# A change to a kernel

A Trainium2 kernel in Tile. Each change is traced through the code before it is run; then its result is given, and at the end why.

## The inputs

From the reference program:

~~~python
D_MODEL = 1024
BATCH = 1
SEQ = 1024
DEPTH = 1
DEC_BATCH = 8
DEC_SEQ = 4
PAST_LEN = 8192
PAGE_SIZE = 128
MLSTM_WIDTH = D_MODEL // 2
MLSTM_HEADS = 4
MLSTM_DH = MLSTM_WIDTH // MLSTM_HEADS
MLSTM_CHUNK = 64
SGU_WIDTH = D_MODEL // 4
SGU_HEADS = 4
SGU_DH = SGU_WIDTH // SGU_HEADS
SGU_CHUNK = 128
POOL_WIDTH = D_MODEL - MLSTM_WIDTH - SGU_WIDTH
POOL_WINDOWS = (2, 4, 8, 16)
POOL_GROUPS = len(POOL_WINDOWS)
POOL_DG = POOL_WIDTH // POOL_GROUPS
POOL_BUF = max(POOL_WINDOWS) - 1
PEER_HEADS = 8
PEER_NKEYS = 128
PEER_EXPERTS = PEER_NKEYS ** 2
PEER_TOPK = 16
PEER_DQ = 256
PEER_DK = PEER_DQ // 2
PEER_BLOCK = 128
ALPHA = (2 * DEPTH) ** 0.25
BETA = (8 * DEPTH) ** -0.25
LN_EPS = 1e-5
IN_COLS = 4 * MLSTM_WIDTH + 2 * MLSTM_HEADS + 2 * SGU_WIDTH + POOL_WIDTH
IN_SPLITS = [int(s) for s in np.cumsum([MLSTM_WIDTH] * 4 + [2 * MLSTM_HEADS] + [SGU_WIDTH] * 2 + [POOL_WIDTH])[:-1]]
kernel_name = 'hymba_mlstm_sgu_pool_peer_deepnorm_step'
~~~

The reference program's inputs, by name, type and shape:

~~~text
x_prompt: float32 [1, 1024, 1024]
x_sample: float32 [8, 4, 1024]
state_mlstm_C: float32 [1, 8, 4, 128, 128]
state_mlstm_n: float32 [1, 8, 4, 128]
state_mlstm_m: float32 [1, 8, 4]
state_pool: float32 [1, 8, 15, 256]
c_prompt: float32 [1, 1024]
c_sample: float32 [8, 1024]
w_ada: float32 [1, 1024, 6144]
b_ada: float32 [1, 6144]
w_in: float32 [1, 1024, 2824]
b_gate: float32 [1, 8]
mh_g: float32 [1, 512]
sgu_g: float32 [1, 256]
sgu_b: float32 [1, 256]
w_s: float32 [1, 4, 128, 128]
b_s: float32 [1, 4, 128]
w_pool: float32 [1, 4, 64, 64]
pool_scale: float32 [1, 256]
w_o: float32 [1, 1024, 1024]
ln1_g: float32 [1, 1024]
ln1_b: float32 [1, 1024]
w_pq: float32 [1, 1024, 2048]
peer_keys: float32 [1, 8, 2, 128, 128]
peer_u: float32 [1, 16384, 1024]
peer_v: float32 [1, 16384, 1024]
ln2_g: float32 [1, 1024]
ln2_b: float32 [1, 1024]
~~~

## The kernel

This version passes the check below. Parts that the changes do not touch are left out, as marked.

~~~python
from contextlib import ExitStack
import concourse.bass as bass
import concourse.tile as tile
from concourse import mybir
from concourse._compat import with_exitstack
F32 = mybir.dt.float32
F16 = mybir.dt.float16
BF16 = mybir.dt.bfloat16
I32 = mybir.dt.int32
U32 = mybir.dt.uint32
U16 = mybir.dt.uint16
AF = mybir.ActivationFunctionType
ALU = mybir.AluOpType
AX = mybir.AxisListType
P = 128
D = 1024
KD = D // P
NT = 8
NS = 32
NB = 8
H = 4
DH = 128
EPS = 1e-5
# ... lines 24 to 50 stand in the diff
NCAND = sum(n for _, n in CANDS)
def _cand_blocks():
# ... lines 53 to 63 left out
def kernel_body(ctx: ExitStack, tc: tile.TileContext, A, O):
    nc = tc.nc
    mm, tr = nc.tensor.matmul, nc.tensor.transpose
    V, S = nc.vector, nc.scalar
    small = ctx.enter_context(tc.tile_pool(name="small", bufs=1))
    dram = ctx.enter_context(tc.tile_pool(name="dram", bufs=1, space=bass.MemoryType.DRAM))
    psum = ctx.enter_context(tc.tile_pool(name="psum", bufs=1, space=bass.MemoryType.PSUM))
    class Scope:
        def __init__(self, name, side=None):
            self.cm = tc.tile_pool(name=name, bufs=1, side=side)
            self.pool = self.cm.__enter__()
        def close(self):
            self.cm.__exit__(None, None, None)
        def tile(self, name, shape, dtype=F32, bufs=1, tag=None):
            return self.pool.tile(list(shape), dtype, name=name, tag=tag or name, bufs=bufs)
    cur = {"front": Scope("front"), "proj": Scope("proj"), "rows": Scope("rows", "right")}
    def fin(name, n=D):
        if "fin" in cur:
            return cur["fin"].tile(name, (P, n), F32, BUFS[n], f"fin{n}")
        return xslab(name, (P, n)) if n == D else stream(name, (P, n))
    def run(*parts):
        busy = [0.0, 0.0, 0.0]
        parts = [[0.0, i, g, None] for i, g in enumerate(parts)]
        now = 0.0
        late = False
        while parts:
            if "late" in ready and not late:
# ... lines 91 to 97 stand in the diff
            now = p[0]
            ahead = AHEAD.get(p[2].__name__, 0)
            tc.cur_priority -= ahead
            c = next(p[2], "end")
            tc.cur_priority += ahead
            if c == "end":
                parts.remove(p)
            elif c[0] == "wait":
                p[3] = c[1]
            else:
                end = now
                for e in range(3):
                    if c[e]:
                        busy[e] = max(busy[e], now) + c[e]
                        end = max(end, busy[e])
                p[0] += (end - now) * next(w for k, w in reversed(PHASES) if k is None or k in ready).get(p[2].__name__, 1.0)
    def xslab(name, shape=(P, D), dtype=F32):
        return cur["front"].tile(name, shape, dtype, BUFS["x"], "x")
    def slab(name, shape=(P, D), dtype=F32):
        return cur["front"].tile(name, shape, dtype, BUFS["s"], "s")
    def stream(name, shape=(P, D)):
        return cur["front"].tile(name, shape, F32, BUFS["ws"], "ws")
    def half(name, shape=(P, 528), dtype=F32):
        return cur["front"].tile(name, shape, dtype, BUFS["h"], "h")
    W = {}
    def bank(name, shape=(P, 512)):
        return psum.tile(list(shape), F32, name=name, tag="f", bufs=5)
    def keep(name, shape, dtype=F32, bufs=1):
        return small.tile(list(shape), dtype, name=name, tag=name, bufs=bufs)
    def work(name, shape, dtype=F32, bufs=1):
        return cur["front"].tile(name, shape, dtype, bufs)
    def load(name, src, dtype=F32, alloc=None):
        t = (alloc or work)(name, src.shape, dtype)
        nc.sync.dma_start(t, src)
        return t
    ada_d = dram.tile([9, 6 * D], F32, name="ada_d")
# ... lines 134 to 139 stand in the diff
    SH2, G1, SC2, G2 = 2048, 3072, 4096, 5120
    cT = half("cT", (P, KD, 32))
    nc.sync.dma_start(cT, A["cT"])
    ident = load("ident", A["ident"], alloc=keep)
    ce = half("ce", (P, KD, 32))
    S.activation(ce, cT, AF.Exp, scale=-1.0)
    V.tensor_scalar(ce, ce, 1.0, None, op0=ALU.add)
# ... lines 147 to 150 left out
    held = {}
    def g_ada(bi):
        cols = [c0 + e for c0 in ((0, 1024), (3072, 2048), (4096, 5120))[bi] for e in (0, 512)]
        ps = bank("ps_ada")
        ab = held[bi] = stream("adab", (P, 512))
# ... lines 156 to 202 left out
                u = cur["proj"].tile("w", (P, kk, w), F32, BUFS["w"])
# ... lines 204 to 206 left out
            u = cur["proj"].tile("w", (P, 2, kk, w), F16, BUFS["w"])
# ... lines 208 to 219 left out
        ps = ((0, 0),) if len(w) == 1 else ((0, 0), (0, 1), (1, 0))
# ... lines 221 to 226 left out
    C = {}
    def load_consts():
        W["g"] = load("w_g", A["w_g"])
        for nm in ("bgT", "cmask", "cmask_s", "id4", "mhgT", "mneg_s", "keep_s", "bmask_s"):
# ... lines 231 to 236 left out
    def load_mix_consts():
        mt = cur["proj"].tile
        C["band"] = load("band", A["band0"], alloc=mt)
        for nm in ("bandp", "band_s", "bandb_s", "psT", "wpool", "wsT", "wsT_s"):
            C[nm] = load(nm, A[nm], alloc=mt)
        for nm in ("sgu_g", "sgu_b"):
            C[nm] = mt(nm, [P, 256])
            nc.sync.dma_start(C[nm], A[nm].to_broadcast([P, 256]))
        for nm, n in (("wsT", P), ("wsT_s", NS)):
            nc.gpsimd.affine_select(out=C[nm], in_=C[nm], pattern=[[0, 4], [1, n]], compare_op=ALU.is_ge, fill=0.0,
                                    base=0, channel_multiplier=-1)
        for nm, n in (("bs", P), ("bs_s", NS)):
            b = C[nm] = mt(nm, [P, 2, n])
            for e in range(2):
                for c in range(2):
                    nc.sync.dma_start(b[64 * e:64 * e + 64, c, :], A[nm][2 * c + e:2 * c + e + 1, :].to_broadcast([64, n]))
# ... lines 253 to 257 left out
    ready = set()
    X_ = {}
    def modulated(t):
        n = NS if t == NT else P
        X = xslab("X", (P, KD, n))
        if t < NT:
            nc.sync.dma_start(X, A["xT"][t])
            for k in range(KD):
                S.activation(X[:, k, :], X[:, k, :], AF.Identity, scale=adaT[:, k % 4, 2 + k // 4, 0:1],
                             bias=adaT[:, k % 4, k // 4, 0:1])
        else:
            nc.sync.dma_start(X, A["xT_s"])
            for k in range(KD):
                x3 = X[:, k, :].rearrange("p (b i) -> p b i", b=NB)
                for a, op in ((1, ALU.mult), (0, ALU.add)):
                    V.tensor_tensor(out=x3, in0=x3,
                                    in1=adaT[:, k % 4, 2 * a + k // 4, 1:9].unsqueeze(2).to_broadcast([P, NB, 4]), op=op)
        pg = bank("pg", (P, 8))
        for k in range(KD):
# ... lines 277 to 284 stand in the diff
    def rstd_of(mv, n, g, eps=EPS):
        v = mv[:n, :, 1]
# ... lines 287 to 289 left out
        V.tensor_scalar(ve, v, eps, None, op0=ALU.add)
        V.tensor_scalar(y.bitcast(I32), ve.bitcast(I32), 1, None, op0=ALU.arith_shift_right)
        V.tensor_scalar(y.bitcast(I32), y.bitcast(I32), -1.0, float(0x5F3759DF), op0=ALU.mult, op1=ALU.add)
        for i in range(3):
            V.tensor_mul(y2, y, y)
            V.tensor_mul(y2, y2, ve)
            V.tensor_scalar(y2, y2, -0.5, 1.5, op0=ALU.mult, op1=ALU.add)
            V.tensor_mul(v if i == 2 else y, y, y2)
    def heads(a):
# ... lines 299 to 305 stand in the diff
        if j < 2:
            for h in range(H):
                product(bh[:, h, :n], t, w, slice(h * P, h * P + P))
            S.activation(dh[:, :, :n], bh[:, :, :n], AF.Copy, scale=f * DH ** -0.5 if j == 0 else f)
        else:
            product(b[:n], t, w)
# ... lines 312 to 318 stand in the diff
                d3 = d[:n, 0:512]
                S.activation(d3, b[:n], AF.Exp, scale=-f)
                S.activation(d3, d3, AF.Ln, bias=1.0)
                S.activation(d3, d3, AF.Exp, scale=-1.0)
        if t == 0:
            held[j, "qkvo"] = d
        elif j < 2:
# ... lines 326 to 345 stand in the diff
            for j, d in enumerate((qT, kT)):
                nc.sync.dma_start(heads(d[:, 0:512])[:, :, :n], heads(qkvo_d[t, :, j, :])[:, :, :n])
            V.memset(VT[:n, :, 128:129], 1.0)
            nc.sync.dma_start(VT[:n, :, 0:128], heads(qkvo_d[t, :n, 2, :]))
        qT, kT = (heads(d[:, 0:512]) for d in (qT, kT))
# ... lines 351 to 355 left out
        R = work("rows", [4, 6, P], bufs=1)
# ... lines 357 to 361 left out
        S.activation(t0, t0, AF.Exp, scale=-1.0)
        S.activation(t0, t0, AF.Ln, bias=1.0)
        V.scalar_tensor_tensor(out=lf, in0=lf, scalar=0.0, in1=t0, op0=ALU.min, op1=ALU.subtract)
        yield 1.8, 0.3, 0.5 * MB
        kb = C["keep_s"] if smp else C["ones"]
        V.tensor_tensor_scan(out=rb, data0=kb[:, :n], data1=lf, initial=0.0, op0=ALU.mult, op1=ALU.add)
# ... lines 368 to 387 left out
        V.tensor_tensor(out=seg(RT[:, 2, :n]), in0=mpb, in1=seg(rm), op=ALU.subtract)
        S.activation(RT[:, 2, :n], RT[:, 2, :n], AF.Exp)
        V.tensor_tensor(out=seg(RT[:, 1, :n]), in0=seg(RT[:, 0, :n]), in1=mend.to_broadcast([4, nb, L]), op=ALU.subtract)
        S.activation(RT[:, 1, :n], RT[:, 1, :n], AF.Exp)
        dec = work("dec", [4, nb] if smp else [4, 1], bufs=1) if not smp else work("dec_s", [4, nb])
        V.tensor_tensor(out=dec.unsqueeze(2), in0=mp.unsqueeze(2), in1=mend, op=ALU.subtract)
        S.activation(dec, dec, AF.Exp)
        mn = work("m_s" if smp else "m", [4, nb], bufs=2)
        V.tensor_tensor(out=mn.unsqueeze(2), in0=seg(rb)[:, :, L - 1:L], in1=mend, op=ALU.add)
        m_prev[t + 1] = mn
        dg = work("dg_s" if smp else "dg", [4, 4, nb], bufs=1)
        V.tensor_tensor(out=dg, in0=dec.unsqueeze(1).to_broadcast([4, 4, nb]),
                        in1=C["id4"].unsqueeze(2).to_broadcast([4, 4, nb]), op=ALU.mult)
# ... lines 401 to 409 left out
        TT = work("TT", [P, 4, 4], bufs=2)
# ... lines 411 to 426 left out
        pK = bank("pK", (P, H, P))
# ... lines 428 to 435 stand in the diff
            pi = bank("pi", (P, 2, 129))
            for j in range(2):
                mm(pi[:n, j, :], lhsT=WP[:n, 2 * hh + j, :n], rhs=VT[:n, 2 * hh + j, 0:129], start=True, stop=True)
# ... lines 439 to 442 left out
        else:
# ... lines 444 to 457 left out
            for hh in range(2):
# ... lines 459 to 462 left out
                for j in range(2):
                    h = 2 * hh + j
                    V.scalar_tensor_tensor(out=Cst[:, h, 0:129], in0=Cst[:, h, 0:129], scalar=dc[:, h:h + 1],
                                           in1=pc[:, j, :], op0=ALU.mult, op1=ALU.add)
# ... lines 467 to 483 stand in the diff
        for h in range(H):
# ... lines 485 to 501 stand in the diff
        if t == 0:
# ... lines 503 to 505 left out
        return half("YA", (P, 4, P)) if h == 0 else heads(cur["proj"].tile("out", (P, 512), F32, 2))
    def y_done(t, h, Y):
        n = NS if t == NT else P
        if t > 0:
            nc.sync.dma_start(ycat_d[t, :, 4 * h:4 * h + 4, :n], Y[:, :, :n])
        ready.add(("y", t, h))
# ... lines 512 to 524 stand in the diff
        mv = keep("mv", [P, 4, 2], bufs=2)
        for g in range(4):
            V.bn_stats(st[:n, g, :], pv4[:, g, :])
        for g in range(4):
# ... lines 529 to 536 stand in the diff
        if smp:
# ... lines 538 to 570 left out
        Y = y_tile(t, 1)
        pb = bank("pb", (P, 2, P))
        ws = C["wsT_s"] if smp else C["wsT"]
# ... lines 574 to 579 left out
        py = bank("py", (P, 2, P))
# ... lines 581 to 584 left out
        V.tensor_tensor(out=Y[:, 2:4, :n], in0=py[:, :, :n], in1=C["psT"].unsqueeze(2).to_broadcast([P, 2, n]), op=ALU.mult)
# ... lines 586 to 592 left out
        mm(pd, lhsT=C["ones"], rhs=dg.rearrange("p h b -> p (h b)"), start=True, stop=True)
# ... lines 594 to 619 left out
        V.tensor_tensor(out=nq.rearrange("p h (b i) -> p h b i", b=NB),
                        in0=qT[:, :, :n].rearrange("p h (b i) -> p h b i", b=NB),
                        in1=nT.unsqueeze(3).to_broadcast([P, H, NB, 4]), op=ALU.mult)
# ... lines 623 to 638 left out
    def bc_row(name, col, t, alloc=slab, n=D):
        s = alloc(name)
        if t < NT:
            nc.sync.dma_start(s[:, 0:n], ada_d[0:1, col:col + n].to_broadcast([P, n]))
        else:
            for i in range(4):
                nc.sync.dma_start(s[i:NS:4, 0:n], ada_d[1:9, col:col + n])
        return s
# ... lines 647 to 652 left out
    rank = keep("rank16", [P, 3, 16, 16], F16)
    for e in range(3):
# ... lines 655 to 668 stand in the diff
        for t in ts:
            for h in range(2):
                yield from wait(("y", t, h))
# ... lines 672 to 674 left out
        for e in range(2):
            for t in ts:
                py[t, e] = bank("py")
            for k in range(0, KD, 2):
                w = stream("wo", (P, 2, 512))
                nc.sync.dma_start(w, A["w_o"][k * P:(k + 2) * P, e * 512:e * 512 + 512].rearrange("(k p) c -> p k c", p=P))
                for t in ts:
                    for j in range(2):
                        mm(py[t, e][:ns[t]], lhsT=Y_[t][:, k + j, :ns[t]], rhs=w[:, j, :], start=(k + j == 0),
                           stop=(k + j == KD - 1))
                yield 1.72 * len(ts), 0, 0.5 * MB
# ... lines 686 to 692 stand in the diff
            n = ns[t]
            x = slab("x")
# ... lines 695 to 699 left out
            if t < NT:
                x2T = X2[t] = slab("x2T", (P, KD, P))
                for e in range(2):
                    pt = bank("pt", (P, 4, P))
                    for j in range(4):
                        k = 4 * e + j
                        tr(pt[:, j, :], z[t][:, k * P:(k + 1) * P], ident)
                        S.activation(x2T[:, k, :], pt[:, j, :], AF.Identity, scale=GB[:, 0, k:k + 1], bias=GB[:, 1, k:k + 1])
# ... lines 708 to 719 stand in the diff
                    pt = bank("pt", (P, 4, P))
# ... lines 721 to 725 left out
    def g_route(ts, early=False):
# ... lines 727 to 770 left out
    def g_choice(ts, early=False):
# ... lines 772 to 802 left out
        V.tensor_tensor(out=DI[:, :, 1:16], in0=TF[:, :, 1:16], in1=TF[:, :, 0:15], op=ALU.subtract)
# ... lines 804 to 817 left out
        V.tensor_tensor(out=G, in0=PV, in1=PV[:, :, 0:1].to_broadcast([n, nh, 16]), op=ALU.subtract)
# ... lines 819 to 827 left out
        V.tensor_tensor(out=GE, in0=over(PF[:, 0]), in1=steps(0), op=ALU.is_ge)
        V.tensor_tensor(out=OF, in0=GE, in1=steps(1), op=ALU.mult)
        V.tensor_tensor(out=PR[:, 0:8:2], in0=PR[:, 0:8:2], in1=GE, op=ALU.mult)
        total(OF)
        yield 0, 2.8, 0
        V.tensor_tensor(out=PF[:, 1], in0=PF[:, 0], in1=OF[:, :, 0, :], op=ALU.subtract)
        V.tensor_tensor(out=GE, in0=over(PF[:, 1]), in1=steps(2), op=ALU.is_ge)
        V.tensor_tensor(out=PR[:, 1:8:2], in0=PR[:, 1:8:2], in1=GE, op=ALU.mult)
        total(PR)
        V.scalar_tensor_tensor(out=IF, in0=PR[:, 0:8:2, 0, :], scalar=float(P), in1=PR[:, 1:8:2, 0, :], op0=ALU.mult,
                               op1=ALU.add)
# ... lines 839 to 841 left out
    scale = keep("scale", [P, 4])
# ... lines 843 to 845 left out
        S.activation(t, t, AF.Abs, scale=32.0)
        S.activation(u, u, AF.Abs)
        V.tensor_add(t, t, u)
        V.tensor_reduce(out=scale[:, 0:1], in_=t, axis=AX.X, op=ALU.max)
        e = scale[:, 0:1].bitcast(I32)
        V.tensor_scalar(e, e, 0x7F800000, None, op0=ALU.bitwise_and)
# ... lines 852 to 858 left out
    def g_x_split(i, t):
        x2T = X2[t]
        d = slab("xs", (P, 2, KD, P), F16)
# ... lines 862 to 867 stand in the diff
        if "rep" not in C:
            C["rep"] = sc.tile("rep", [P, P, BB], F16)
            V.tensor_copy(C["rep"], iota16.unsqueeze(2).to_broadcast([P, P, BB]))
        IF, G = (top[t][2][:, e].rearrange("p h j -> p (h j)") for e in range(2))
        pt = bank("ptg", (P, 2, P))
# ... lines 873 to 879 left out
        fl = sc.tile("fl", [P, P], F32, 2)
        V.tensor_copy(fx[:, 0:2, :], ix)
        V.tensor_scalar(fx[:, 2, :], pt[:, 1, :], SG_, None, op0=ALU.mult)
        V.scalar_tensor_tensor(out=fx[:, 3, :], in0=pt[:, 1, :], scalar=SG_, in1=fx[:, 2, :], op0=ALU.mult,
                               op1=ALU.subtract)
        V.tensor_copy(fl, fx[:, 3, :])
        yield 0.4, 1.0, 0
# ... lines 887 to 901 stand in the diff
                    for e in range(2):
                        mm(pg[:, j, :], lhsT=ab[:, 0, :, t4 + j], rhs=ab[:, 1 + e, :, t4 + j], start=(e == 0), stop=(e == 1))
                t0 = b * BB % TB + t4
                for e in range(2):
                    S.activation(gs[e][:, :, t0:t0 + 4].rearrange("p c t -> p t c"), pg[:, :, 64 * e:64 * e + 64], AF.Copy)
                yield 0.6, 1.1, 0.4 * MB
# ... lines 908 to 931 stand in the diff
                V.scalar_tensor_tensor(out=us[:, 1], in0=u, scalar=SU, in1=us[:, 0], op0=ALU.mult, op1=ALU.subtract)
        pv3 = A["peer_v"].rearrange("(a b) d -> a b d", b=P)
# ... lines 934 to 939 left out
        def sp_v(x):
            if x in VR:
                v = VR.pop(x)
# ... lines 943 to 959 stand in the diff
                                   op1=ALU.mult)
# ... lines 961 to 983 left out
                E[i] = cur["fin"].tile(f"e{i}", (P, D))
# ... lines 985 to 989 left out
        def end(i):
# ... lines 991 to 999 stand in the diff
        ng = nch // GROUP
# ... lines 1001 to 1014 left out
        nv = 0
        last = None
        for j, op in enumerate(ops):
            if last:
                (coef if last[0] == "s" else acc)(*last[1:])
                if last[:3] == ("o", ng - 1, 1):
# ... lines 1021 to 1031 stand in the diff
                sp_v(nv)
                ld_v(nv + 2)
                nv += 1
# ... lines 1035 to 1041 stand in the diff
    fold = load("fold", A["fold"], alloc=keep)
    it32 = half("iota128", (P, P))
# ... lines 1044 to 1052 left out
        s = cur["rows"].tile("row", (P, D), F32, NROW)
# ... lines 1054 to 1056 left out
    def u_items(t):
# ... lines 1058 to 1060 left out
        x2 = cur["rows"].tile("x2u", [P, D])
# ... lines 1062 to 1071 left out
        def step(k):
            if not smp and k % 16 == 0:
# ... lines 1074 to 1080 stand in the diff
            yield lambda k=k: step(k)
        def finish():
# ... lines 1083 to 1100 left out
    def v_items(t):
        smp = t == NT
        cT_, iT = coef[t]
        pv = [psum.tile([P, 512], F32, name=f"acc{e}", tag=f"acc{e}", bufs=1) for e in range(2)]
        nj = 8 if smp else 32
        hold = {}
        for j in range(nj):
            for q in range(4):
                def step(j=j, q=q):
# ... lines 1110 to 1121 left out
                    def use():
                        for e in range(2):
                            mm(pv[e][32 * q:32 * q + 32, :], lhsT=l, rhs=s[:, e * 512:e * 512 + 512], start=(j == 0),
                               stop=(j == nj - 1), skip_group_check=True)
                    return use
                yield step
        def finish():
# ... lines 1129 to 1141 stand in the diff
                    mm(b[:NS], lhsT=fold, rhs=fs[e], start=True, stop=True)
                    src.append(b)
# ... lines 1144 to 1149 left out
    R = {}
    def load_rows():
        for nm in ("g2", "ln1_g", "ln1_b", "ln2_g", "ln2_b"):
            R[nm] = cur["fin"].tile("r_" + nm, (P, D))
            nc.sync.dma_start(R[nm], (ada_d[0:1, G2:G2 + D] if nm == "g2" else A[nm]).to_broadcast([P, D]))
    def alpha_x1(x, n):
        V.scalar_tensor_tensor(out=x[:n], in0=x[:n], scalar=ALPHA, in1=R["ln1_g"][:n], op0=ALU.mult, op1=ALU.mult)
        V.scalar_tensor_tensor(out=x[:n], in0=R["ln1_b"][:n], scalar=ALPHA, in1=x[:n], op0=ALU.mult, op1=ALU.add)
    ahead = {}
    def g_ahead(t):
# ... lines 1160 to 1162 left out
        ahead[t] = x, bc_row("g2s", G2, t, lambda nm: cur["fin"].tile(nm, (P, D))) if t == NT else R["g2"]
        yield
        yield
        alpha_x1(x, n)
# ... lines 1167 to 1193 stand in the diff
            V.scalar_tensor_tensor(out=x1[:n], in0=x1[:n], scalar=ALPHA, in1=r[:n], op0=ALU.mult, op1=ALU.mult)
            V.tensor_add(z[:n, c], z[:n, c], x1[:n])
# ... lines 1196 to 1198 left out
        for e in range(2):
            c = slice(e * 512, e * 512 + 512)
            r = par_row("ln2_g", c)
            V.tensor_mul(z[:n, c], z[:n, c], r[:n])
            r = par_row("ln2_b", c)
# ... lines 1204 to 1212 stand in the diff
        cur["build"] = Scope("build")
        ready.add("build")
# ... lines 1215 to 1220 stand in the diff
        cur["build"].close()
        cur["front"].close()
        cur["dense"] = Scope("dense")
        cur["fin"] = Scope("fin")
        cur["front"] = Scope("late")
        ready.add("late")
        BUFS["ws"] = 2
        BUFS["s"] = 5
        BUFS["t"] = 2
        dense = g_dense(cur["dense"])
        while "last" not in ready:
            yield next(dense)
        flush(0)
        cur["front"].close()
# ... lines 1235 to 1245 stand in the diff
            for t in ts:
                if j == 0:
# ... lines 1248 to 1255 left out
    def g_even():
        for t in range(0, NT + 1, 2):
            yield from g_rec(t)
    def g_odd():
        for t in range(1, NT, 2):
            yield from g_rec(t)
    def g_gates():
        yield from wait("build")
        for i, t in enumerate(DENSE):
            yield from wait(("routed", t))
# ... lines 1266 to 1272 stand in the diff
    def g_mixed():
        yield from wait(("ada", 2))
        before = None
        for ts in FRONT:
            if before:
                yield from wait(("routing", before[0]))
            yield from g_mix(ts)
            ready.add(("mixed", ts[0]))
            before = ts
        yield from wait("late")
        for ts in BACK:
            yield from g_mix(ts)
            ready.add(("mixed", ts[0]))
            yield from wait(("routed", ts[-1]))
    def g_routed():
        for ts in FRONT + BACK:
            yield from wait(("mixed", ts[0]))
            ready.add(("routing", ts[0]))
            yield from g_route(ts, early=(ts[0] == 0))
    def g_chosen():
        for ts in list(FRONT) + list(BACK):
            yield from wait(("scored", ts[0]))
            yield from g_choice(ts, early=(ts[0] == 0))
            if ts == FRONT[-1]:
# ... lines 1297 to 1308 stand in the diff
        nu = nv = iu = iv = 0
        soon = iter(())
        done = []
        while todo or us or vs or done:
            if us is None and todo and (todo[0], 0) in ready and len(done) < 2:
                t = todo.pop(0)
                us, iu = list(u_items(t)), 0
                nu = len(us) - 1
            if vs is None and done:
                vs, iv = list(v_items(done[0])), 0
                nv = len(vs) - 1
# ... lines 1320 to 1341 stand in the diff
                if R and iv >= nv - 24 and iv % 4 == 0:
# ... lines 1343 to 1349 stand in the diff
                yield from wait(need or (todo[0], 0))
# ... lines 1351 to 1358 stand in the diff
_OUTS = {
# ... lines 1360 to 1430 left out
def kernel(**inputs):
# ... lines 1432 to 1434 left out
    nc = bacc.Bacc("TRN2", target_bir_lowering=False, num_devices=1)
# ... lines 1436 to 1442 stand in the diff
    Cp = o["C_p"]
# ... lines 1444 to 1452 left out
~~~

## The check

Each version is built for the chip and then run in the instruction-level simulator with its race detector on. The run must end, and the outputs must be finite and agree with the reference within bounds. A version can fail by a data race, a semaphore race, a deadlock, NaN or inf, wrong values, a read of memory that it has not written, or a refusal by the build. The simulator fills memory that was never written with NaN and refuses most reads of bytes that still belong to an earlier tile. Tile gives a tile its slot at its first write; tiles of one tag take their slots in the order in which the code first writes them, while other ready work may be reordered; a deadlock over slots is found when the kernel is built. The race detector takes semaphore waits and drains, with what follows from them, as order. Queue order serves between TensorE's matmuls and transposes, except in the row-tile case below; on another engine it does not order a compute instruction's write after an earlier compute instruction's read, whatever the distance. It also counts as data races, when nothing orders them, two engines on one PSUM bank and 32-partition quadrant, reads included; two matmuls from different row tiles of one tiling mode into one bank and quadrant; and two Pool instructions in which different Q7 cores both read or both write the same 16 partitions, the cores being counted from each operand's start partition. A wait on an engine's compute instruction covers its earlier compute instructions. Most reads of SBUF or PSUM bytes last written under another tensor's name are refused, padding included.

## Change 1, to the kernel above

~~~diff
--- before.py
+++ after.py
@@ -24,27 +24,34 @@
 ALPHA = 2.0 ** 0.25
 FAR = 1.0e4
 LOW = -3.0e38
-BUFS = {"ws": 3, "x": 2, "s": 6, "h": 8, "w": 3, "t": 4, D: 1, D // 2: 2}
+BUFS = {"ws": 5, "x": 2, "s": 6, "h": 8, "w": 3, "t": 4, D: 1, D // 2: 2}
 LAG = 4
-AHEAD = {}
-AHEAD_U, AHEAD_V, AHEAD_F = 0, 0, 4000
+AHEAD = {"g_mixed": 1000, "g_routed": 1000, "g_even": 1000, "g_odd": 1000}
+SPLIT = 1
+COND = "ada", 0
+EARLY = "proj", "gate"
+LATE = 0
+HOLD = {}
+AHEAD_S, AHEAD_U, AHEAD_V, AHEAD_F = 2000, 2000, 2000, 4000
+NORM, NORM4, KWA, MHA = 0, 0, 0, 0
 PHASES = (
-    (None, {"g_main": 1.0, "g_even": 0.7, "g_odd": 0.7, "g_mixed": 0.5, "g_routed": 0.5, "g_gather": 0.7}),
+    (None, {"g_main": 0.96, "g_even": 0.72, "g_odd": 0.72, "g_mixed": 0.5, "g_routed": 0.5, "g_gather": 0.66}),
     (("routed", 0), {"g_main": 1.0, "g_even": 0.6, "g_odd": 0.6, "g_mixed": 0.6, "g_routed": 0.6, "g_gather": 0.5}),
     ("build", {"g_gates": 0.7, "g_even": 0.5, "g_odd": 0.5, "g_mixed": 0.5, "g_routed": 0.5, "g_gather": 0.7}),
     ("late", {"g_gather": 0.8}),
 )
-NROW = 7
+NROW = 5
 MB = 2.78
-GATHERED = (0, 1, 6, 7, NT)
-DENSE = (2, 3, 4, 5)
-PASSES = [0, 1], [2, 3, 4, 5, 6, 7, 8]
-FRONT = [0, 1], [2, 3], [4, 5], [6]
-BACK = [7, NT],
+GATHERED = (0,5,6,7,NT)
+DENSE = (1,2,3,4)
+PASSES = [0],[1,2,3,4,5,6,7,8]
+FRONT = [0],[1,2],[5],[3,4]
+BACK = [6,7],[NT]
 ND = len(DENSE) * P
 TB = 32
 BB = 16
 NL = 6
+PRE = [4 * g + 3 for g in range(32)]
 GROUP = 4
 SW, SU, SV, SG_, SC = 2.0 ** 8, 2.0 ** 8, 2.0 ** 6, 2.0 ** 12, 0.25
 CANDS = [(j, 16 // (j + 1)) for j in range(16)]
@@ -91,7 +98,7 @@
                 late = True
                 now = max(busy)
                 for x in parts:
-                    x[0] = now
+                    x[0] = now if x[2].__name__ == "g_gather" else now + LATE
             p = min(x for x in parts if x[3] is None or x[3] in ready)
             if p[3] is not None:
                 p[0], p[3] = max(p[0], now), None
@@ -134,6 +141,7 @@
     ycat_d = dram.tile([NT + 1, P, KD, P], F32, name="ycat_d")
     G_d = dram.tile([ND // TB, P, P, TB], F32, name="G_d")
     qkvo_d = dram.tile([NT + 1, P, 4, 512], F32, name="qkvo_d")
+    sd_d = dram.tile([max(len(PRE), 1), P, ND], F32, name="sd_d")
     xd_d = dram.tile([len(DENSE), P, 2, KD, P], F16, name="xd_d")
     x1_d = dram.tile([NT + 1, P, D], F32, name="x1_d")
     x2_d = dram.tile([NT + 1, P, D], F32, name="x2_d")
@@ -277,8 +285,8 @@
             mm(pg[:n, :], lhsT=X[:, k, :n], rhs=W["g"][:, k, :], start=(k == 0), stop=(k == KD - 1))
         S.activation(gates[:n, t, :], pg[:n, :], AF.Copy)
         X_[t] = [X]
-        if t not in PASSES[0]:
-            d = cur["proj"].tile(f"X{t}", (P, 2, KD, n), F16)
+        if SPLIT or t not in PASSES[0]:
+            d = cur["proj"].tile(f"X{t if t > 1 else 6 + t}", (P, 2, KD, n), F16)
             X_[t] = [d[:, 0], d[:, 1]]
             S.activation(d[:, 0], X, AF.Copy)
             V.tensor_sub(d[:, 1], X, d[:, 0])
@@ -299,7 +307,7 @@
         return a.rearrange("p (h c) -> p h c", h=H)
     def g_proj(t, j, w):
         n = NS if t == NT else P
-        f = 1.0 if t in PASSES[0] else 1.0 / SW
+        f = 1.0 / SW if SPLIT or t not in PASSES[0] else 1.0
         d = half("QKVO"[j]) if t == 0 else cur["proj"].tile("out", (P, 512), F32, 2)
         b = bank("pj")
         dh, bh = heads(d[:, 0:512]), heads(b)
@@ -312,7 +320,7 @@
             if j == 2 and t == 0:
                 d4 = heads(d)
                 V.memset(d4[:, :, 128:129], 1.0)
-                S.activation(d4[:, :, 0:128], bh, AF.Copy)
+                S.activation(d4[:, :, 0:128], bh, AF.Copy, scale=f)
             elif j == 2:
                 S.activation(d[:n], b[:n], AF.Copy, scale=f)
             else:
@@ -326,20 +334,20 @@
             nc.sync.dma_start(heads(qkvo_d[t, :, j, :])[:, :, :n], dh[:, :, :n])
         else:
             nc.sync.dma_start(qkvo_d[t, :n, j, :], d[:n])
-        if j == 3:
-            ready.add(("proj", t))
-        yield 6.9 if t in PASSES[0] else 5.2, 0, 0.25 * MB
+        if j >= 2:
+            ready.add((("proj", "gate")[j - 2], t))
+        yield 5.2 if SPLIT or t not in PASSES[0] else 6.9, 0, 0.25 * MB
     gates = work("gates", [P, NT + 1, 8])
     def g_rec(t):
         if t > 0:
             yield from wait(("state", t - 1))
-        yield from wait(("proj", t))
+        yield from wait((EARLY[t > 1], t))
         smp = t == NT
         n = NS if smp else P
         nb = NB if smp else 1
         L = n // nb
         if t == 0:
-            qT, kT, VT, SG = (held.pop((j, "qkvo")) for j in range(4))
+            qT, kT, VT = (held.pop((j, "qkvo")) for j in range(3))
             VT = heads(VT)
         else:
             qT, kT, VT = half("Q"), half("K"), half("VT", (P, H, 132))
@@ -428,8 +436,12 @@
         for h in range(H):
             tr(pK[:n, h, :], kT[:, h, :n], ident)
         KW = half("KW", (P, 512))
-        V.tensor_tensor(out=KW[:n, :].rearrange("p (h d) -> p h d", h=H), in0=pK[:n],
-                        in1=TT[:n, 1, :].unsqueeze(2).to_broadcast([n, H, P]), op=ALU.mult)
+        if KWA:
+            for h in range(H):
+                S.activation(KW[:n, h * P:h * P + P], pK[:n, h], AF.Copy, scale=TT[:n, 1, h:h + 1])
+        else:
+            V.tensor_tensor(out=KW[:n, :].rearrange("p (h d) -> p h d", h=H), in0=pK[:n],
+                            in1=TT[:n, 1, :].unsqueeze(2).to_broadcast([n, H, P]), op=ALU.mult)
         yield 0.9, 0.6, 0
         HN = half("HN", (P, H, 132))
         for hh in range(2):
@@ -467,17 +479,18 @@
             if t == NT - 1:
                 nc.sync.dma_start(O["C_p"], Cst[:, :, 0:129])
             yield 0.9, 0.9, 0
+        ready.add(("state", t))
+        yield from wait(("gate", t))
         if t > 0:
             SG = half("SG")
             nc.sync.dma_start(SG[:n, 0:512], qkvo_d[t, :n, 3, :])
+        else:
+            SG = held.pop((3, "qkvo"))
         SG = SG[:n, 0:512]
-        ready.add(("state", t))
         dn = work("dn", [P, 4], bufs=1)
         V.scalar_tensor_tensor(out=dn[:n], in0=HN[:n, :, 128], scalar=-1.0, in1=TT[:n, 3, :], op0=ALU.mult, op1=ALU.max)
         V.tensor_tensor(out=dn[:n], in0=dn[:n], in1=HN[:n, :, 128], op=ALU.max)
         V.reciprocal(dn[:n], dn[:n])
-        V.tensor_tensor(out=HN[:n, :, 0:128], in0=HN[:n, :, 0:128], in1=dn[:n].unsqueeze(2).to_broadcast([n, H, 128]),
-                        op=ALU.mult)
         yield 0, 1.2, 0
         st = keep("st", [P, 4, 6], bufs=2)
         mv = keep("mv", [P, 4, 2], bufs=2)
@@ -485,17 +498,22 @@
             V.bn_stats(st[:n, h, :], HN[:n, h, 0:128])
         for h in range(H):
             V.bn_aggr(mv[:n, h, :], st[:n, h, :])
+        for _ in range(2):
+            V.tensor_mul(mv[:n, :, 1], mv[:n, :, 1], dn[:n])
         rstd_of(mv, n, 4)
-        for h in range(H):
-            V.tensor_scalar(HN[:n, h, 0:128], HN[:n, h, 0:128], mv[:n, h, 0:1], mv[:n, h, 1:2], op0=ALU.subtract,
-                            op1=ALU.mult)
+        V.tensor_mul(mv[:n, :, 1], mv[:n, :, 1], dn[:n])
+        normalize4(HN[:n, :, 0:128], HN[:n, :, 0:128], mv[:n])
         V.tensor_tensor(out=HN[:n, :, 0:128], in0=HN[:n, :, 0:128], in1=SG.rearrange("p (h d) -> p h d", h=H), op=ALU.mult)
         yield 0, 3.8, 0
         Y = y_tile(t, 0)
         pa = bank("pa", (P, H, P))
         for h in range(H):
             tr(pa[:, h, :n], HN[:n, h, 0:128], ident[:n, :n])
-        V.tensor_tensor(out=Y[:, :, :n], in0=pa[:, :, :n], in1=C["mhgT"].unsqueeze(2).to_broadcast([P, 4, n]), op=ALU.mult)
+        if MHA:
+            for h in range(H):
+                S.activation(Y[:, h, :n], pa[:, h, :n], AF.Copy, scale=C["mhgT"][:, h:h + 1])
+        else:
+            V.tensor_tensor(out=Y[:, :, :n], in0=pa[:, :, :n], in1=C["mhgT"].unsqueeze(2).to_broadcast([P, 4, n]), op=ALU.mult)
         y_done(t, 0, Y)
         yield 0.5, 0.6, 0
     def y_tile(t, h):
@@ -512,13 +530,13 @@
     def g_mixers(t, wvp, wu):
         smp = t == NT
         n = NS if smp else P
-        f = 1.0 if t in PASSES[0] else 1.0 / SW
+        f = 1.0 / SW if SPLIT or t not in PASSES[0] else 1.0
         mt = cur["proj"].tile
         pvp = bank("pvp")
         product(pvp[:n, :], t, wvp)
         pin[t] = work("pin", [P, 256], F32, 2)
         S.activation(pin[t][:n], pvp[:n, 256:512], AF.Copy, scale=f)
-        yield 6.9 if t in PASSES[0] else 5.2, 0, 0
+        yield 5.2 if SPLIT or t not in PASSES[0] else 6.9, 0, 0
         VN = mt("VN", [P, 4, 64])
         pv4 = pvp[:n, 0:256].rearrange("p (g d) -> p g d", g=4)
         st = keep("st", [P, 4, 6], bufs=2)
@@ -529,8 +547,7 @@
             V.bn_aggr(mv[:n, g, :], st[:n, g, :])
         rstd_of(mv, n, 4, EPS / f ** 2)
         vn = VN[:n]
-        for g in range(4):
-            V.tensor_scalar(vn[:, g, :], pv4[:, g, :], mv[:n, g, 0:1], mv[:n, g, 1:2], op0=ALU.subtract, op1=ALU.mult)
+        normalize4(vn, pv4, mv[:n])
         vf = vn.rearrange("p g d -> p (g d)")
         V.tensor_mul(vf, vf, C["sgu_g"][:n])
         V.tensor_add(vf, vf, C["sgu_b"][:n])
@@ -655,14 +672,32 @@
         nc.sync.dma_start(rk[:, e % 2], A["rank"][e:e + 1, :].to_broadcast([P, 256]))
         V.tensor_copy(rank[:, e].rearrange("p r j -> p (r j)"), rk[:, e % 2])
     X2 = {}
-    def ln_rows(z, n):
+    def normalize(out, x, mv):
+        if NORM and "fin2" not in ready:
+            V.scalar_tensor_tensor(out=mv[:, 0:1], in0=mv[:, 0:1], scalar=-1.0, in1=mv[:, 1:2], op0=ALU.mult, op1=ALU.mult)
+            S.activation(out, x, AF.Identity, scale=mv[:, 1:2], bias=mv[:, 0:1])
+        else:
+            V.tensor_scalar(out, x, mv[:, 0:1], mv[:, 1:2], op0=ALU.subtract, op1=ALU.mult)
+    def normalize4(out, x, mv):
+        if NORM4:
+            V.scalar_tensor_tensor(out=mv[:, :, 0], in0=mv[:, :, 0], scalar=-1.0, in1=mv[:, :, 1], op0=ALU.mult, op1=ALU.mult)
+        for h in range(H):
+            if NORM4:
+                S.activation(out[:, h], x[:, h], AF.Identity, scale=mv[:, h, 1:2], bias=mv[:, h, 0:1])
+            else:
+                V.tensor_scalar(out[:, h], x[:, h], mv[:, h, 0:1], mv[:, h, 1:2], op0=ALU.subtract, op1=ALU.mult)
+    def ln_rows(z, n, gb=None):
         st = keep("st", [P, 4, 6], bufs=2)
         mv = keep("mv", [P, 4, 2], bufs=2)
         for e in range(2):
             V.bn_stats(st[:n, e, :], z[:n, e * 512:e * 512 + 512])
         V.bn_aggr(mv[:n, 0, :], st[:n, 0:2, :])
         rstd_of(mv[:, 0:1, :], n, 1)
-        V.tensor_scalar(z[:n], z[:n], mv[:n, 0, 0:1], mv[:n, 0, 1:2], op0=ALU.subtract, op1=ALU.mult)
+        if gb:
+            V.scalar_tensor_tensor(out=z[:n], in0=z[:n], scalar=mv[:n, 0, 0:1], in1=gb[0][:n], op0=ALU.subtract, op1=ALU.mult)
+            V.scalar_tensor_tensor(out=z[:n], in0=z[:n], scalar=mv[:n, 0, 1:2], in1=gb[1][:n], op0=ALU.mult, op1=ALU.add)
+        else:
+            normalize(z[:n], z[:n], mv[:n, 0])
     def g_mix(ts):
         ns = {t: NS if t == NT else P for t in ts}
         py, z = {}, {}
@@ -686,7 +721,8 @@
             for t in ts:
                 if t not in z:
                     z[t] = slab("z")
-                g = bc_row("g1", G1 + e * 512, t, stream, 512)
+                if t == ts[0] or t == NT:
+                    g = bc_row("g1", G1 + e * 512, t, stream, 512)
                 V.tensor_mul(z[t][:ns[t], e * 512:e * 512 + 512], py[t, e][:ns[t]], g[:ns[t], 0:512])
         for t in ts:
             Y_.pop(t)
@@ -708,12 +744,21 @@
                 yield 1.8, 0, 0
             if t in DENSE:
                 yield from g_x_split(DENSE.index(t), t)
+            elif t < NT:
+                x2 = slab("x2")
+                for e in range(2):
+                    pt = bank("pt", (P, 4, P))
+                    for j in range(4):
+                        tr(pt[:, j, :], x2T[:, 4 * e + j, :], ident)
+                    S.activation(x2[:, e * 512:e * 512 + 512], pt.rearrange("p j c -> p (j c)"), AF.Copy)
+                nc.sync.dma_start(x2_d[t], x2)
+                yield 1.8, 0, 0.5 * MB
             else:
                 for col, op in ((SC2, ALU.mult), (SH2, ALU.add)):
                     r = bc_row("sc2", col, t)
                     V.tensor_tensor(out=z[t][:n], in0=z[t][:n], in1=r[:n], op=op)
                 nc.sync.dma_start(x2_d[t, :n, :], z[t][:n])
-                yield 0, 2.3, 1.5 * MB
+                yield 0, 2.3, 0.5 * MB
             if t == NT:
                 x2T = X2[t] = slab("x2T", (P, KD, P))
                 for e in range(2):
@@ -862,6 +907,7 @@
         S.activation(d[:, 0], x2T, AF.Copy, scale=scale[:, 0:1])
         V.scalar_tensor_tensor(out=d[:, 1], in0=x2T, scalar=scale[:, 0:1], in1=d[:, 0], op0=ALU.mult, op1=ALU.subtract)
         nc.sync.dma_start(xd_d[i], d)
+        ready.add(("split", t))
         yield 0, 1.2, 0.5 * MB
     def g_weights(i, t):
         sc = cur["build"]
@@ -887,15 +933,15 @@
         for b in range(P // BB):
             ab = sc.tile("ab", [P, 3, P, BB], F16, 2)
             f = [fx[:, j, b * BB:b * BB + BB].unsqueeze(1).to_broadcast([P, P, BB]) for j in range(4)]
-            eq = sc.tile("eq", [P, P, BB], F16)
+            eq = ab[:, 2]
             V.tensor_tensor(out=ab[:, 0], in0=C["rep"], in1=f[0], op=ALU.is_equal)
             V.tensor_tensor(out=eq, in0=C["rep"], in1=f[1], op=ALU.is_equal)
             V.tensor_tensor(out=ab[:, 1], in0=eq, in1=f[2], op=ALU.mult)
-            V.tensor_tensor(out=ab[:, 2, :, NL:], in0=eq[:, :, NL:], in1=f[3][:, :, NL:], op=ALU.mult)
+            V.tensor_tensor(out=eq[:, :, NL:], in0=eq[:, :, NL:], in1=f[3][:, :, NL:], op=ALU.mult)
             for j in range(NL):
-                S.activation(ab[:, 2, :, j], eq[:, :, j], AF.Copy, scale=fl[:, b * BB + j:b * BB + j + 1])
+                S.activation(eq[:, :, j], eq[:, :, j], AF.Copy, scale=fl[:, b * BB + j:b * BB + j + 1])
             if b * BB % TB == 0:
-                gs = [sc.tile("gs", [P, 64, TB], F32, 3) for _ in range(2)]
+                gs = [sc.tile("gs", [P, 64, TB], F32, 2) for _ in range(2)]
             for t4 in range(0, BB, 4):
                 pg = bank("pgm", (P, 4, P))
                 for j in range(4):
@@ -908,24 +954,54 @@
             if (b + 1) * BB % TB == 0:
                 for e in range(2):
                     nc.sync.dma_start(G_d[i * (P // TB) + b * BB // TB, :, 64 * e:64 * e + 64, :], gs[e])
+    def scores(ps, us, xd):
+        m = 0
+        for a, b in ((0, 0), (0, 1), (1, 0)):
+            for k in range(KD):
+                mm(ps, lhsT=us[a][:, k, :], rhs=xd[:, :, b, k, :], start=(m == 0), stop=(m == 23))
+                m += 1
+    def g_pre():
+        yield from wait("build")
+        for t in DENSE:
+            yield from wait(("split", t))
+        cur["xd"] = Scope("xd", "right")
+        xd = cur["xd"].tile("xd", [P, len(DENSE), 2, KD, P], F16)
+        C["xd"] = xd
+        for i in range(len(DENSE)):
+            nc.sync.dma_start(xd[:, i], xd_d[i])
+        for i, n in enumerate(PRE):
+            u = xslab("up", (P, KD, P))
+            nc.sync.dma_start(u, A["peer_uT"][n])
+            us = [half("us", (P, KD, P), F16) for _ in range(2)]
+            S.activation(us[0], u, AF.Copy, scale=SU)
+            V.scalar_tensor_tensor(out=us[1], in0=u, scalar=SU, in1=us[0], op0=ALU.mult, op1=ALU.subtract)
+            ps = bank("psd", (P, len(DENSE), P))
+            scores(ps, us, xd)
+            o = half("so", (P, ND))
+            S.activation(o, ps.rearrange("p i t -> p (i t)"), AF.Copy)
+            nc.sync.dma_start(sd_d[i], o)
+            yield 5.15, 1.1, 0.75 * MB
+        ready.add("pre")
     def g_dense(sc):
         nch = P
         npair = GROUP // 2
         U, US, GL, PS, COEF, VR, VS, ACC, PO = ({} for _ in range(9))
-        xd = sc.tile("xd", [P, len(DENSE), 2, KD, P], F16)
-        nc.sync.dma_start(xd, xd_d.rearrange("i p a k t -> p i a k t"))
+        xd = C["xd"]
         for i in range(len(DENSE)):
             ACC[i] = sc.tile(f"acc{i}", [P, D])
         def ld_g(q):
             if q < nch // 4:
                 w = GL[q] = sc.tile("g8", [P, ND // TB, 4, TB], F32, 2)
                 nc.sync.dma_start(w, G_d[:, :, 4 * q:4 * q + 4, :].rearrange("b p c t -> p b c t"))
-        def ld_u(n):
-            if n < nch:
+        todo = [n for n in range(nch) if n not in PRE]
+        def ld_u(i):
+            if i < len(todo):
+                n = todo[i]
                 U[n] = sc.tile("u", [P, KD, P], F32, 2)
                 nc.sync.dma_start(U[n], A["peer_uT"][n])
-        def sp_u(n):
-            if n < nch:
+        def sp_u(i):
+            if i < len(todo):
+                n = todo[i]
                 u = U.pop(n)
                 us = US[n] = sc.tile("us", [P, 2, KD, P], F16, 2)
                 S.activation(us[:, 0], u, AF.Copy, scale=SU)
@@ -943,17 +1019,21 @@
                 vs = VS[x] = sc.tile("vs", [P, 2, 2, 512], F16, 2 * npair)
                 S.activation(vs[:, 0], v, AF.Copy, scale=SV)
                 V.scalar_tensor_tensor(out=vs[:, 1], in0=v, scalar=SV, in1=vs[:, 0], op0=ALU.mult, op1=ALU.subtract)
+        def ld_s(n):
+            if n in PRE:
+                PS[n] = sc.tile("act", [P, ND], F32, 3)
+                nc.sync.dma_start(PS[n], sd_d[PRE.index(n)])
         def mm_s(n):
             us = US.pop(n)
-            ps = PS[n] = bank("psd", (P, len(DENSE), P))
-            m = 0
-            for a, b in ((0, 0), (0, 1), (1, 0)):
-                for k in range(KD):
-                    mm(ps, lhsT=us[:, a, k, :], rhs=xd[:, :, b, k, :], start=(m == 0), stop=(m == 23))
-                    m += 1
+            PS[n] = bank("psd", (P, len(DENSE), P))
+            scores(PS[n], (us[:, 0], us[:, 1]), xd)
         def coef(n):
-            ps = PS.pop(n).rearrange("p i t -> p (i t)")
-            t = sc.tile("act", [P, ND], F32, 2)
+            ps = PS.pop(n)
+            if n in PRE:
+                t = ps
+            else:
+                ps = ps.rearrange("p i t -> p (i t)")
+                t = sc.tile("act", [P, ND], F32, 3)
             S.activation(t, ps, AF.Gelu, scale=scale[:, 1:2])
             t3 = t.rearrange("p (b t) -> p b t", t=TB)
             V.scalar_tensor_tensor(out=t3, in0=t3, scalar=scale[:, 2:3], in1=GL[n // 4][:, :, n % 4, :], op0=ALU.mult,
@@ -991,9 +1071,7 @@
             z = ACC[i]
             V.tensor_mul(z, z, R["g2"])
             V.tensor_add(z, z, E[i])
-            ln_rows(z, P)
-            V.tensor_mul(z, z, R["ln2_g"])
-            V.tensor_add(z, z, R["ln2_b"])
+            ln_rows(z, P, (R["ln2_g"], R["ln2_b"]))
             nc.sync.dma_start(O["y_p"][DENSE[i] * P:(DENSE[i] + 1) * P, :], z)
         E = {}
         more = ready_end()
@@ -1021,11 +1099,14 @@
                     end(last[3])
             if op[0] == "s":
                 n = op[1]
-                ld_u(n + 2)
                 if n % 4 == 1:
                     ld_g(n // 4 + 1)
-                mm_s(n)
-                sp_u(n + 1)
+                ld_s(n + 1)
+                if n not in PRE:
+                    i = todo.index(n)
+                    ld_u(i + 2)
+                    mm_s(n)
+                    sp_u(i + 1)
             else:
                 out(*op[1:])
             if j >= len(ops) - 8 or (op[-1] % 2 and (op[0] == "o" or n < GROUP)):
@@ -1035,7 +1116,12 @@
             if j > len(ops) - 60 and j % 3 == 0:
                 next(more, None)
             last = op
-            yield (5.15, 1.77 + 2.2, 3.7) if op[0] == "s" else (2.58, 0.66, 0)
+            if op[0] == "o":
+                yield 2.58, 0.66, 0
+            elif op[1] in PRE:
+                yield 0, 2.9, 3.0
+            else:
+                yield 5.15, 1.77 + 2.2, 3.7
         acc(*last[1:])
         end(last[3])
         yield 0, 5, 0
@@ -1074,7 +1160,7 @@
                 V.tensor_copy(ii[:, k:k + 16], IF[:, k:k + 16])
             s = gather("peer_u", ii[:, k:k + 1])
             def use():
-                V.tensor_tensor_reduce(out=s, in0=s, in1=x2, scale=1.0, scalar=0.0, op0=ALU.mult, op1=ALU.add,
+                V.scalar_tensor_tensor(out=s, in0=s, scalar=1.0, in1=x2, op0=ALU.mult, op1=ALU.mult,
                                        accum_out=sv[:, k:k + 1])
             return use
         for k in range(NS if smp else P):
@@ -1129,13 +1215,10 @@
             src = pv
             if smp:
                 src = []
-                if R:
-                    f = cur["fin"].tile("zf", (P, D))
-                    fs = [f[:, 0:512], f[:, 512:1024]]
-                else:
-                    fs = [fin("fsum", 512) for _ in range(2)]
+                f = cur["rows"].tile("row", (P, D), F32, NROW)
+                fs = [f[:, 0:512], f[:, 512:1024]]
                 for e in range(2):
-                    V.tensor_copy(fs[e], pv[e])
+                    (S.activation(fs[e], pv[e], AF.Copy) if e else V.tensor_copy(fs[e], pv[e]))
                 yield 0, 1.2, 0
                 for e in range(2):
                     b = bank("pfold")
@@ -1167,27 +1250,25 @@
         yield
     def g_finish(t, n, src):
         x, g2 = ahead.pop(t)
-        z = cur["fin"].tile("zf", (P, D))
+        z = cur["rows"].tile("row", (P, D), F32, NROW) if t == NT else cur["rows"].tile("z", (P, D))
         for e in range(2):
             c = slice(e * 512, e * 512 + 512)
             V.tensor_mul(z[:n, c], src[e][:n], g2[:n, c])
         yield 0, 1.2, 0
         V.tensor_add(z[:n], z[:n], x[:n])
         yield 0, 1.2, 0
-        ln_rows(z, n)
-        yield 0, 3, 0
-        V.tensor_mul(z[:n], z[:n], R["ln2_g"][:n])
-        yield 0, 1.2, 0
-        V.tensor_add(z[:n], z[:n], R["ln2_b"][:n])
+        ln_rows(z, n, (R["ln2_g"], R["ln2_b"]))
+        yield 0, 4.2, 0
         nc.sync.dma_start(O["y_s"] if t == NT else O["y_p"][t * P:(t + 1) * P, :], z[:n])
         yield 0, 1.2, 1.5
     def finish_tile(t, n, src):
-        z = bc_row("g2", G2, t, fin)
+        z = cur["rows"].tile("z", (P, D))
+        for e in range(2):
+            S.activation(z[:n, e * 512:e * 512 + 512], src[e][:n], AF.Copy)
         for e in range(2):
             c = slice(e * 512, e * 512 + 512)
-            V.tensor_mul(z[:n, c], src[e][:n], z[:n, c])
-        for e in range(2):
-            c = slice(e * 512, e * 512 + 512)
+            r = bc_row("g2", G2 + e * 512, t, lambda nm: fin(nm, 512), 512)
+            V.tensor_mul(z[:n, c], z[:n, c], r[:n, 0:512])
             x1 = fin("x1f", 512)
             nc.sync.dma_start(x1[:n], x1_d[t, :n, c])
             r = par_row("ln1_g", c)
@@ -1204,9 +1285,8 @@
             V.tensor_add(z[:n, c], z[:n, c], r[:n])
         nc.sync.dma_start(O["y_s"] if t == NT else O["y_p"][t * P:(t + 1) * P, :], z[:n])
     def g_main():
+        yield from g_ada(0)
         load_consts()
-        load_mix_consts()
-        yield from g_ada(0)
         for ts in PASSES:
             yield from g_first(ts)
         cur["proj"].close()
@@ -1215,6 +1295,7 @@
         for t in DENSE:
             yield from wait(("weights", t))
         yield from wait("chosen")
+        yield from wait("pre")
         for t in (NT - 1, NT):
             yield from wait(("y", t, 0))
         flush(0)
@@ -1235,11 +1316,12 @@
         cur["fin"].close()
         cur["fin"] = Scope("fin2")
         load_rows()
-        with tc.manual_schedule():
-            yield from dense
+        yield from dense
     def g_first(ts):
-        split = ts is not PASSES[0]
+        split = SPLIT or ts is not PASSES[0]
         w = load_block(0, split=split)
+        if ts is PASSES[0]:
+            load_mix_consts()
         for j in range(4):
             wn = load_block(j * 512 + 512 if j < 3 else 2312, split=split)
             yield 0, 4.5 if split else 0, 2 * MB
@@ -1266,7 +1348,7 @@
             yield from g_weights(i, t)
             ready.add(("weights", t))
     def g_cond():
-        yield from wait(("ada", 0))
+        yield from wait(COND)
         yield from g_ada(1)
         yield from g_ada(2)
         yield from g_scale()
@@ -1297,12 +1379,14 @@
                 ready.add("chosen")
         ready.add("last")
     pend = []
+    def sooner(ahead, f):
+        tc.cur_priority -= ahead
+        r = f()
+        tc.cur_priority += ahead
+        return r
     def flush(n):
         while len(pend) > n:
-            ahead, use = pend.pop(0)
-            tc.cur_priority -= ahead
-            use()
-            tc.cur_priority += ahead
+            sooner(*pend.pop(0))
     def g_gather():
         todo = list(GATHERED)
         t = us = vs = None
@@ -1320,22 +1404,22 @@
             need = None
             if us:
                 need = ("routed", t) if iu == nu else (t, 7 if t == NT else iu // 16)
-            if us and need in ready and (not vs or iu * nv <= 1.4 * iv * nu):
+            if us and need in ready and (not vs or iu * nv <= 1.4 * (iv - HOLD.get(t, 0) * nv) * nu):
                 if iu == nu:
                     flush(0)
-                    tc.cur_priority -= AHEAD_F
-                    us[-1]()
-                    tc.cur_priority += AHEAD_F
+                    sooner(AHEAD_F, us[-1])
                     us = None
                     done.append(t)
                     continue
-                pend.append((AHEAD_U, us[iu]()))
+                pend.append((AHEAD_U, sooner(AHEAD_S, us[iu])))
                 iu += 1
                 c = 0, 1.14, 1.46
             elif vs:
                 if iv == nv:
                     flush(0)
-                    yield from vs[-1]()
+                    end = vs[-1]()
+                    while (x := sooner(AHEAD_F, lambda: next(end, None))):
+                        yield x
                     vs = None
                     done.pop(0)
                     continue
@@ -1343,7 +1427,7 @@
                     if iv == nv - 24:
                         soon = g_ahead(done[0])
                     next(soon, None)
-                pend.append((AHEAD_V, vs[iv]()))
+                pend.append((AHEAD_V, sooner(AHEAD_S, vs[iv])))
                 iv += 1
                 c = 0.43, 0, 1.46
             else:
@@ -1351,8 +1435,8 @@
                 continue
             flush(LAG)
             yield c
-    run(g_main(), g_even(), g_odd(), g_gates(), g_cond(), g_mixed(), g_routed(), g_chosen(), g_gather())
-    for nm in ("fin", "dense", "rows"):
+    run(g_main(), g_even(), g_odd(), g_gates(), g_pre(), g_cond(), g_mixed(), g_routed(), g_chosen(), g_gather())
+    for nm in ("fin", "dense", "xd", "rows"):
         cur[nm].close()
 def wait(key):
     yield "wait", key
@@ -1436,7 +1520,7 @@
     arrays = _arrays(np, inputs)
     A = {k: nc.dram_tensor(f"in_{k}", v.shape, F32, kind="ExternalInput").ap() for k, v in arrays.items()}
     O = {k: nc.dram_tensor(f"out_{k}", s, F32, kind="ExternalOutput").ap() for k, s in _OUTS.items()}
-    with tile.TileContext(nc) as tc:
+    with tile.TileContext(nc, schedule_with_timeline_sim=True) as tc:
         kernel_body(tc, A, O)
     r = run_bass_kernel_spmd(nc, [{f"in_{k}": v for k, v in arrays.items()}], core_ids=[0]).results[0]
     o = {k: np.asarray(r[f"out_{k}"]) for k in _OUTS}
~~~

### Trace

1. Hunks in order.
- Constants: `ws` 3 to 5, `NROW` 7 to 5, `SPLIT = 1`, `PASSES = [0],[1,2,3,4,5,6,7,8]`, new GATHERED, DENSE, FRONT and BACK, and `PRE` with 32 chunks.
- `run`: a `LATE` offset of 0. New DRAM tile `sd_d`.
- `modulated`: the f16 split tile is now made for every t, under the name `f"X{t if t > 1 else 6 + t}"`.
- `g_proj`: f is 1/SW for all t; V of tile 0 is scaled; ready keys "proj" at j=2 and "gate" at j=3.
- `g_rec`: waits on EARLY, takes SG later, folds dn into the variance; KWA and MHA branches are off.
- `g_mixers`, `normalize`, `normalize4`, `ln_rows(gb)`: reorganised normalisation.
- `g_mix`: one g1 row shared per group; x2 rebuilt by transposes for gathered tiles below NT.
- `g_weights`: `eq` aliases `ab[:, 2]`, `gs` 3 to 2 buffers.
- `g_pre`, `scores`, `ld_s`: 32 chunk scores computed early through `sd_d`; the `xd` pool on the right side.
- u items: `scalar_tensor_tensor` with `accum_out`.
- Finishing: `rows` tags "row" and "z" replace "zf" and "fsum".
- `g_main`, `g_first`, gather priorities, closing order, timeline scheduling.

2. Scaling. With SPLIT set, weights of pass 0 load with `split=True`, and f = 1/SW. Q and K take `scale=f * DH ** -0.5` or f; V of tile 0 now takes `scale=f`; O takes `scale=-f`. The mixers use `EPS / f ** 2`. All four products of tile 0 are consistent, so this closes.

3. dn folding. Before, HN was divided by the denominator and then normalised. Now the raw variance is multiplied twice by dn, `rstd_of` forms 1/sqrt(var·dn² + eps), and a third product gives dn·rstd, applied to HN minus the raw mean. That equals (HN·dn − mean·dn)·rstd. Algebra agrees.

4. `eq = ab[:, 2]`. The products write `eq[:, :, NL:]` in place from itself at equal addresses, and ScalarE rewrites columns 0 to 5 in place. `ab[:, 1]` is computed from `eq` earlier in the code, so Tile orders its read before the later writes. No fault shows.

5. The split tile's name, by hand. t=0 gives "X6", t=1 gives "X7", t=2 to 8 give "X2" to "X8". `Scope.tile` uses `tag=tag or name` and `bufs=1`, so each name owns one slot. In pass 0, `[0]` takes X6; tile 0 is finished with in that pass, and t=6 may take the slot in pass 1 after it. In pass 1, the list is 1 to 8, so t=1 takes X7 and t=7 takes X7 as well. Are both live together?

6. `g_first` loads `w = load_block(0)`, then runs `for j in range(4):` outside and `for t in ts:` inside, with work specific to `if j == 0:`. The lines beneath that condition are left out, but a tile's X has to be made before its first product, and that condition is the only first-visit place printed. The first trip j=0 covers t=1, 2, ..., 7, 8. The trip j=1 starts again at t=1, whose `product(b[:n], t, w)` (or the per-head form for j<2) takes tile t's operand. `X_[1] = [d[:, 0], d[:, 1]]` was set once and is the view of the first X7 tile. The same tile is used again at j=2 and j=3, and by `product(pvp[:n, :], t, wvp)` in the mixers. So the first X7 tile has readers in code long after `modulated(7)` writes the second one.

7. Can the scheduler free the slot by running tile 1's later products before tile 7's j=0 product? The second X7 tile gets its slot at its first write, `S.activation(d[:, 0], X, AF.Copy)` of t=7. That needs the release of the first X7, which depends on all its accessors, including the j=1 product of t=1. That product writes `b = bank("pj")`. All such banks share tag "f" with `bufs=5`, and tiles of one tag are first written in code order. In code order the pj bank of (t=7, j=0) stands before the pj bank of (t=1, j=1). Its first write is a matmul reading `X_[7]`, the second X7 tile.

8. Closing the loop: the second X7's first write waits for the first X7's release; that release waits for the (1, 1) product; that product's bank may be first written only after the (7, 0) bank; the (7, 0) bank is first written by a matmul that reads the second X7. This is a cycle with no timing in it. Extra PSUM slots would not break it, since the order of first writes is the constraint, not the count. The "w" tag adds a second one: a pass loads four projection blocks and more from 2312 on, with three buffers, and block 0's slot cannot be released before (7, 0) and (8, 0) have read it.

9. Was it absent before? The earlier PASSES were `[0, 1], [2, ..., 8]` and only t not in PASSES[0] made a split tile, under `f"X{t}"`, so X2 to X8 were distinct within the pass. The offset `6 + t` suits tiles 0 and 1 sharing pass 0. Moving tile 1 into the same pass as tile 7 is what makes two live tiles share one slot.

10. Remaining places, briefly. `sd_d[i]` is written in `g_pre` and read through `PRE.index(n)`; "pre" is awaited before the dense generator runs, and Tile tracks the DRAM tile. First trip: PRE[0]=3, so `ld_s(n + 1)` at n=2 loads it, and n=3 uses it. `todo.index(n)` covers the other 96 chunks, so `ld_u(i + 2)` and `sp_u(i + 1)` stay paired. In `g_mix`, reusing `g` for a group is sound because prefill tiles share row 0 of `ada_d`; NT has its own group. `finish_tile` fills "z" before reading it. The dense `"psd"` bank is [128, 4, 128] F32, 2 KiB, one bank. None of these comes before the cycle.

11. Weighing. The X7 cycle lies in pass 1, is independent of priorities and input values, and involves only slot order, so the builder should meet it while scheduling, before any simulation. The left-out lines of `g_first` would have to drop the j-outer order to avoid it, which the printed loop head contradicts. Forecast: the build reports a deadlock over the slot of tag "X7", with the second tile's write waiting on a release that waits on it.

Verdict before the run: it deadlocks (chance of passing: 4 in 100).

### Result

The version deadlocked.

~~~text
DeadlockException: Deadlock detected!
Tile w_1051 (needed by I-1054, InstActivation from kernel.py::221) is waiting for a slot of tag 'w' (without tag= or offset=, a tile's tag is its name) of pool 'proj' (bufs=3); all of that tag's slots are held by w_1024, w_1033, w_1042.
Tile X7_2213 (needed by I-2214, InstActivation from kernel.py::291) is waiting for a slot of tag 'X7' (without tag= or offset=, a tile's tag is its name) of pool 'proj' (bufs=1); all of that tag's slots are held by X7_1088.
Tile CT_s_6971 (needed by I-6972, InstDMACopy from kernel.py::617) is waiting for a slot of tag 'x' of pool 'front' (bufs=2); all of that tag's slots are held by X_2193, X_2407.
Tile wf_2639 (needed by I-2640, InstDMACopy from kernel.py::219) is waiting for a slot of tag 's' of pool 'front' (bufs=6); all of that tag's slots are held by wf_1052, wf_1056, wf_2626, wf_2630, wf_2635, x2T_1547.
Tile wpq_2648 (needed by I-2649, InstDMACopy from kernel.py::783) is waiting for a slot of tag 'ws' of pool 'front' (bufs=5); all of that tag's slots are held by wpq_2370, wpq_2388, wpq_2458, wpq_2577, wpq_2611.
Tile keys_2608 (needed by I-2609, InstDMACopy from kernel.py::778) is waiting for a slot of tag 'keys' (without tag= or offset=, a tile's tag is its name) of pool 'front' (bufs=2); all of that tag's slots are held by keys_2367, keys_2455.
If the tiles on a line above must be live at the same time, raise bufs= for their tag or give some of them another tag.
  line 1523, in kernel: with tile.TileContext(nc, schedule_with_timeline_sim=True) as tc:
~~~

## Trying a fix

Steps 5 to 8 found this fault: in pass 1, tile 7's `X7_2213` waits for the single slot that tile 1's `X7_1088` holds. The `6 + t` names only suit tiles 0 and 1 together in pass 0; restoring that grouping separates the lifetimes without a further 4 KiB slot.

~~~diff
--- before.py
+++ after.py
@@ -45,5 +45,5 @@
 GATHERED = (0,5,6,7,NT)
 DENSE = (1,2,3,4)
-PASSES = [0],[1,2,3,4,5,6,7,8]
+PASSES = [0, 1], [2, 3, 4, 5, 6, 7, 8]
 FRONT = [0],[1,2],[5],[3,4]
 BACK = [6,7],[NT]
~~~

Tiles 0 and 1 take X6 and X7 in pass 0, and all their products stand in code before tiles 6 and 7 reuse those slots. Within pass 1 the names X2 to X8 are distinct, so the cycle is gone, and no pool grows. The risk is a hidden fault: a new slot cycle among the shared tags under the changed groups and schedule, a space overflow in a later phase, or a race. Chance of passing: 66 in 100.

The patched version passed the check.

The pass confirms that separating tiles 1 and 7 by pass removes the deadlock, and no second fault showed. The patch takes back the change's own grouping of the passes, in which tile 1 belonged to the second pass, and keeps the rest of the change. The name expression is another place to mend, with a distinct name for tile 1 and, by count, a further 4 KiB slot; whether that fits was not run. The patched version was not run on a chip.

## Why change 1 failed

The deciding rule is that a slot passes on only after its holder's last reader. It comes from the stated slot rule together with the order of first writes within a tag, and the message's line on the held slot bears it out.

Before the change, no tile of `PASSES[0]` made a split tile, and the others were named `f"X{t}"`, which differ within a pass. With the two-tile first pass restored, the folding of tiles 0 and 1 onto later names is safe: their last readers stand in code before the later tiles' first writes.

On a chip. The build stops while the instructions are being ordered, so no program exists and nothing reaches a chip.

The trace in hindsight. Steps 5 to 8 decided the verdict, and they hold: t=1 and t=7 both give "X7", and block order keeps the first alive past the second's first write. The counts hold on recomputation: PRE[0] is 3, and 128 minus 32 leaves 96 chunks.

The message bears out the slot of "X7" and lists a waiting tile of tag "w", which step 8 calls "a second one". It lists no tile of tag "f", so the PSUM order loop of steps 7 and 8 is argued from the first-write rule and not shown by the run. Step 6 rested partly on left-out lines under `if j == 0:`; the message agrees with it. The patched version passed with three "w" buffers and five "f" banks unchanged, so neither count needed raising once the two tiles were in different passes.

To carry over. When a change regroups loop iterations whose tile names are computed from the index, list the names within each group. Two iterations that map to one single-buffer tag can deadlock the build when the earlier tile still has readers that must come after the later tile's first write or its uses.
